# A change to a kernel

A Trainium2 kernel in raw Bass. Each change is traced through the code before it is run; then its result is given, and at the end why.

## The inputs

From the reference program:

~~~python
D_MODEL = 1024
BATCH = 1
SEQ = 256
DEPTH = 2
HEAD_DIM = 64
DIFF_HEADS = 4
DIFF_VDIM = 2 * HEAD_DIM
SB_HEADS = 8
DIFF_WIDTH = DIFF_HEADS * DIFF_VDIM
SB_WIDTH = SB_HEADS * HEAD_DIM
MIX_WIDTH = DIFF_WIDTH + SB_WIDTH
DIFF_QK = DIFF_HEADS * 2 * HEAD_DIM
SB_QK = SB_HEADS * HEAD_DIM
IN_WIDTH = 2 * DIFF_QK + DIFF_WIDTH + 2 * SB_QK + SB_WIDTH
Q_BLOCK = 128
PEER_HEADS = 8
N_KEYS = 128
N_EXPERTS = N_KEYS * N_KEYS
PEER_TOPK = 16
HALF_Q = 128
QUERY_DIM = 2 * HALF_Q
TOKEN_CHUNK = 128
DEEPNORM_ALPHA = (2.0 * DEPTH) ** 0.25
DEEPNORM_BETA = (8.0 * DEPTH) ** -0.25
LN_EPS = 1e-5
RMS_EPS = 1e-5
DH = 64
QBLK = 128
NSA_HEADS = 8
NSA_GROUPS = 2
NSA_R = NSA_HEADS // NSA_GROUPS
L_CMP = 32
D_CMP = 16
CMP_HIDDEN = 128
L_SLC = 64
N_SEL = 8
WINDOW = 512
MLA_HEADS = 4
MLA_NOPE = 64
MLA_ROPE = 32
MLA_V = 64
MLA_Q_LORA = 384
MLA_KV_LORA = 128
ROPE_THETA = 10000.0
FOX_HEADS = 4
XA_HEADS = 4
MEM_LEN = 256
D_FF = 4 * D_MODEL
T5_BUCKETS = 32
T5_MAX_DIST = 128
NEG = -1e30
def setup_inputs(seed=0):
    out = dict(first_inputs(seed))
    for name, value in second_inputs(seed + 1).items():
        if name != "x":
            out[name + "_2"] = value
    return out
def setup_inputs(seed=0):
    import zlib
    import numpy as np
    out = dict(_drawn_inputs(seed))
    spreads = {}
    factors = {'lam_q2': 3.022,
     'subln_g': 4.596,
     'cmp_pe_2': 7.113,
     'mla_q_norm_2': 8.0,
     'mla_kv_norm_2': 8.0}
    for name, (base, spread) in spreads.items():
        noise = np.random.default_rng([zlib.crc32(name.encode()), seed]).standard_normal(out[name].shape)
        drawn = base * np.exp(spread * noise) if base else spread * noise
        out[name] = __import__('jax').numpy.asarray(drawn.astype(out[name].dtype))
    for name, factor in factors.items():
        out[name] = (out[name] * factor).astype(out[name].dtype)
    return out
~~~

## The kernel

This version passes the check below. Parts that the changes do not touch are left out, as marked.

~~~python
import itertools
import math
from contextlib import ExitStack
import numpy as np
import concourse.bass as bass
from concourse import mybir
F32 = mybir.dt.float32
F32R = mybir.dt.float32r
U32 = mybir.dt.uint32
ALU = mybir.AluOpType
ACT = mybir.ActivationFunctionType
AX = mybir.AxisListType
P = 128
SEQ, D = 256, 1024
TT = SEQ // P
KC = D // P
LAYERS = 2
SLOTS = 4
TILE = 2048
NEG = -1e30
ALPHA = (2.0 * LAYERS) ** 0.25
HD = 64
# ... lines 23 to 26 left out
A_KEYS = A_LN1 + 1
A_WQ = A_KEYS + 1
A_EXP = A_WQ + 8
# ... lines 30 to 37 left out
B_GATE = B_CMP + 2
# ... lines 39 to 53 left out
BLK = 16
GATES = SEQ * P // 2
BF16 = mybir.dt.bfloat16
ARENA = GATES + BLK * 512 + 2 * TILE + 2 * KC * SEQ + 2 * (P + 4 * P // 2) * 4
EARLY = 12
# ... lines 59 to 78 left out
class Steps:
    def __init__(self, eng, sem, start, per_layer, layer):
        self.eng, self.sem, self.n = eng, sem, 0
        self.start, self.per_layer, self.layer = start, per_layer, layer
    def after(self, ins):
        self.n += 1
        ins.then_inc(self.sem, 1)
        self.eng.wait_ge(self.sem, self.layer * self.per_layer + (self.start + self.n))
# ... lines 87 to 89 left out
def program(nc, stream, x_in, consts, table, scratch, out):
    ctx = ExitStack()
    with ctx:
        def sb(name, shape, dt=F32):
            return ctx.enter_context(nc.sbuf_tensor(name, shape, dt))
        def sem(name):
            return ctx.enter_context(nc.semaphore(name))
        x = sb("x", [P, TT, D])
        xT = sb("xT", [P, KC, SEQ])
# ... lines 99 to 102 left out
        arena_at = nc.sbuf_base
# ... lines 104 to 115 left out
        ps = [ctx.enter_context(nc.psum_tensor(f"ps{i}", [P, 512], F32)) for i in range(8)]
# ... lines 117 to 125 left out
        x_h, x_l = part("x_h", KC, SEQ), part("x_l", KC, SEQ)
# ... lines 127 to 139 left out
        def room(n, start=None):
            if start is not None:
                at[0] = start
            at[0] += n
            assert at[0] <= ARENA
            return arena[:, at[0] - n:at[0]]
        def slot(k):
            return ring[:, k % SLOTS, :]
        def low_of(k):
            return ring_l[:, k % SLOTS, :]
        def chunks(k):
            return slot(k).rearrange("p (c n) -> p c n", c=KC)
        slot_full = [sem(f"slot_full{s}") for s in range(SLOTS)]
        tile_done = sem("tile_done")
        small_read = sem("small_read")
        loaded = sem("loaded")
        ln_var, ln_std, ln_x = sem("ln_var"), sem("ln_std"), sem("ln_x")
        acc_first, ln_half = sem("acc_first"), sem("ln_half")
        xt_mm, xt_ready = sem("xt_mm"), sem("xt_ready")
        dve_step = sem("dve_step")
        stored = sem("stored")
        PA, PB = A_TILES // SLOTS, B_TILES // SLOTS
        def arrived(eng, block, l, k, i=0):
            base = l * PA if block == 1 else l * PB + LAYERS * PA
            eng.wait_ge(slot_full[k % SLOTS], (base + i + (k // SLOTS + 1)) * 16)
        def finished(eng, block, l, k, i=0):
            base = l * A_TILES if block == 1 else l * B_TILES + LAYERS * A_TILES
            eng.wait_ge(tile_done, base + 4 * i + (k + 2))
        def up_features(w, src, bank):
            for fb in range(2):
                for c in range(KC):
                    last = nc.tensor.matmul(ps[bank][:, fb * SEQ:(fb + 1) * SEQ], w[:, c, fb * P:(fb + 1) * P],
                                            src[:, c, :], start=(c == 0), stop=(c == KC - 1))
            return last
# ... lines 174 to 180 left out
        def up_tokens(w, src, bank, n=256):
# ... lines 182 to 194 left out
        def down_by_tokens(tiles, first, ready=None):
# ... lines 196 to 212 left out
            for which in range(len(tiles)):
                some(1, 1, which).then_inc(tile_done, 1)
        def up_as_turned(pe, m, w, bank, release):
            for fb in range(2):
                for c in range(KC):
                    if fb == 0:
                        pe.wait_ge(xt_ready, 2 * KC * m + (KC + c + 1))
                    if fb == 1 and c == KC // 2:
                        release()
                    last = nc.tensor.matmul(ps[bank][:, fb * SEQ:(fb + 1) * SEQ], w[:, c, fb * P:(fb + 1) * P],
                                            xT[:, c, :], start=(c == 0), stop=(c == KC - 1))
            return last
        def norm_read(pe, n):
            pe.wait_ge(ln_x, n * TT + TT)
            pe.sem_inc(tile_done, 1)
# ... lines 228 to 237 left out
        def act_turned(act, m, tt, first, last, which=None):
            for c in range(first, last):
# ... lines 240 to 247 left out
                ins.then_inc(xt_ready, 1)
        def act_norm(act, n, which, other=None):
# ... lines 250 to 269 left out
        def dve_norm(dve, step, n, block, l, k, added):
# ... lines 271 to 304 left out
            for tt in range(TT):
                nc.vector.tensor_tensor(x[:, tt, :], x[:, tt, :], slot(k)[:, D:2 * D], ALU.add).then_inc(ln_x, 1)
        sc_first = sem("sc_first")
        sc_mm, sm_max, sm_exp, sm_p = sem("sc_mm"), sem("sm_max"), sem("sm_exp"), sem("sm_p")
        pt_mm, pt_ev, pv_mm = sem("pt_mm"), sem("pt_ev"), sem("pv_mm")
# ... lines 310 to 345 left out
        def act_units(act, base, units, fill_out=None, after=None):
            def exps(u):
# ... lines 348 to 350 left out
                klen = units[u]["keys"]
                for m in range(2):
                    last = nc.scalar.activation(E[:, u % 2, m, 0:klen], S[:, u % 2, m, 0:klen], ACT.Exp,
# ... lines 354 to 356 left out
            for u in range(len(units)):
# ... lines 358 to 364 left out
                n, maps = units[u]["keys"] // P, units[u]["turned"]
                nc.scalar.activation(PT[:, u % 2, 0:maps, 0:n, :],
                                     ps[6][:, :].rearrange("p (m k q) -> p m k q", m=2, k=2)[:, 0:maps, 0:n, :],
                                     ACT.Copy).then_inc(pt_ev, 1)
                if after is not None:
                    after(u)
        def dve_units(dve, step, base, units, scale_probs, after=None):
            def bias(u):
                w = units[u]
                klen = w["keys"]
# ... lines 375 to 381 left out
                elif w["minus"] is None:
# ... lines 383 to 385 left out
                else:
                    for m in range(2):
                        last = nc.vector.scalar_tensor_tensor(s[:, m, :], raw[:, m, :], w["minus"][m], w["table"][m],
                                                              ALU.subtract, ALU.add)
# ... lines 390 to 400 left out
        def plain_scale(unit, u, step):
            klen = unit["keys"]
# ... lines 403 to 411 left out
        S = room(1024).rearrange("p (u m k) -> p u m k", u=2, m=2)
# ... lines 413 to 430 left out
        cand = room(TT * 256).rearrange("p (t n) -> p t n", t=TT)
        cand2 = room(TT * 256).rearrange("p (t n) -> p t n", t=TT)
        best = room(TT * P).rearrange("p (t h n) -> p t h n", t=TT, h=8)
        pos = room(TT * P).bitcast(U32).rearrange("p (t h n) -> p t h n", t=TT, h=8)
        half_u = room(2 * P).bitcast(U32).rearrange("p (s h n) -> p s h n", s=2, h=8)
        half_f = room(2 * P).rearrange("p (s h n) -> p s h n", s=2, h=8)
        hot = room(8 * 256).rearrange("p (h n a) -> p h n a", h=8, a=16)
        chosen = room(TT * 3 * P).rearrange("p (t s k) -> p t s k", t=TT, s=3)
        gexp = room(TT * P).rearrange("p (t h n) -> p t h n", t=TT, h=8)
# ... lines 440 to 446 stand in the diff
            sem(n) for n in ("o_copied", "ms_ready", "ms_root", "o_scaled", "ot_mm", "mix_ready"))
        z_mm, z_kept, z_abs, z_exp, z_log, z_fail = (
            sem(n) for n in ("z_mm", "z_kept", "z_abs", "z_exp", "z_log", "z_fail"))
        z_sum, z_exp_in, z_w, z_pv, z_out = (sem(n) for n in ("z_sum", "z_exp_in", "z_w", "z_pv", "z_out"))
        keys_ready, wq_ev, key_mm, key_ev = sem("keys_ready"), sem("wq_ev"), sem("key_mm"), sem("key_ev")
        g_diff, g_exp, chosen_ready, sel_mm, sel_ev = (
            sem(n) for n in ("g_diff", "g_exp", "chosen_ready", "sel_mm", "sel_ev"))
        hot_ready, hot_mm, gate_ev = sem("hot_ready"), sem("hot_mm"), sem("gate_ev")
# ... lines 455 to 460 stand in the diff
            for h in range(4):
                off = 0 if qt else P
                t = alibi[:, h, off:256]
                diff_units.append(dict(keys=P * (qt + 1), qt=qt, h=h, table=[t, t], scale=1.0, minus=None, gate=None,
                                       turned=1))
        def diff_scores(w, m, out):
            part = slice(64 * m, 64 * m + 64)
            return nc.tensor.matmul(out, qk[part, w["h"], w["qt"] * P:(w["qt"] + 1) * P],
                                    qk[part, 4 + w["h"], 0:w["keys"]], start=True, stop=True)
        def diff_values(w, m, pt):
            if m:
                return diff_values.last
            n = w["keys"] // P
# ... lines 474 to 478 left out
        def diff_scale(unit, u, step):
            klen = unit["keys"]
# ... lines 481 to 485 left out
        def tile_chunks(t):
            return t.rearrange("p (c n) -> p c n", c=KC)
        def pe_up(pe, k, s, g, i, j, between=None):
            pe.wait_ge(lo_ready, 2 * s + 8 * i + (2 * j + 2))
            pe.wait_ge(u_act, g + 4 * i + (j + 1))
            uh, ul = tile_chunks(tile_h[:, j % 2, :]), tile_chunks(low_of(k + j))
            for fb in range(2):
                out = ps[4 + j % 2][:, fb * SEQ:(fb + 1) * SEQ]
                f = slice(fb * P, (fb + 1) * P)
                for c in range(KC):
                    nc.tensor.matmul(out, uh[:, c, f], x_h[:, c, :], start=(c == 0), stop=False)
                    nc.tensor.matmul(out, uh[:, c, f], x_l[:, c, :], start=False, stop=False)
                    ins = nc.tensor.matmul(out, ul[:, c, f], x_h[:, c, :], start=False, stop=(c == KC - 1))
                    if c == 2 and between is not None:
                        between(fb)
            ins.then_inc(tile_done, 1)
        def pe_up_block(pe, k, s, g, x_split):
            with pe.Fori(0, BLK // 4) as i:
                pe.wait_ge(xl_ready, x_split + 1)
                for j in range(4):
                    pe_up(pe, k, s, g, i, j)
        def pe_down_block(pe, k, s, g, first, last):
            def add(i, j, opens=False):
# ... lines 509 to 514 left out
                ins.then_inc(tile_done, 1)
            def products(j, b, tt, half, start=False, stop=False):
                t = slice(b * SEQ + tt * P, b * SEQ + (tt + 1) * P)
                wh, wl = w_hl[j % 2][:, 0, t], w_hl[j % 2][:, 1, t]
                out = ps[2 * tt + half][:, :]
                n = slice(b * D + half * 512, b * D + half * 512 + 512)
                vh, vl = tile_h[:, j % 2, n], low_of(k + j)[:, n]
                nc.tensor.matmul(out, wh, vh, start=start, stop=False)
                nc.tensor.matmul(out, wh, vl, start=False, stop=False)
                return nc.tensor.matmul(out, wl, vh, start=False, stop=stop)
            def add_last_two(i):
# ... lines 526 to 536 left out
                for half in range(2):
                    ins = products(2, 1, 1, half)
                    if half:
                        ins.then_inc(tile_done, 1)
# ... lines 541 to 544 left out
                ins.then_inc(tile_done, 1)
# ... lines 546 to 548 left out
            with pe.Fori(1 if first else 0, BLK // 4 - (1 if last else 0)) as i:
# ... lines 550 to 555 left out
        def pe_project(pe, kind, k, s, j, bank):
            pe.wait_ge(lo_ready, 2 * s + (2 * j + 2))
            wh, wl = tile_chunks(tile_h[:, j % 2, :]), tile_chunks(low_of(k + j))
            for a in range(2):
                part = slice(a * P, (a + 1) * P)
                out = ps[bank][:, a * SEQ:(a + 1) * SEQ]
                for c in range(KC):
                    if kind == "features":
                        three = ((wh[:, c, part], x_h[:, c, :]), (wh[:, c, part], x_l[:, c, :]),
                                 (wl[:, c, part], x_h[:, c, :]))
                    else:
                        three = ((x_h[:, c, part], wh[:, c, :]), (x_h[:, c, part], wl[:, c, :]),
                                 (x_l[:, c, part], wh[:, c, :]))
# ... lines 569 to 571 left out
        def act_high_half(act, k, j, hf):
            n = slice(1024 * hf, 1024 * hf + 1024)
            nc.scalar.activation(tile_h[:, j % 2, n], slot(k + j)[:, n], ACT.Copy).then_inc(hi_ready, 1)
        def dve_low_half(dve, k, s, j, hf):
            n = slice(1024 * hf, 1024 * hf + 1024)
            dve.wait_ge(hi_ready, 2 * s + (2 * j + hf + 1))
            nc.vector.tensor_tensor(low_of(k + j)[:, n], slot(k + j)[:, n], tile_h[:, j % 2, n].bitcast(F32),
                                    ALU.subtract).then_inc(lo_ready, 1)
        def act_high(act, block, l, k, i, j):
            arrived(act, block, l, k + j, i)
            finished(act, block, l, k + j - 2, i)
            for hf in range(2):
                n = slice(1024 * hf, 1024 * hf + 1024)
                nc.scalar.activation(tile_h[:, j % 2, n], slot(k + j)[:, n], ACT.Copy).then_inc(hi_ready, 1)
        def act_apply(act, block, l, k, i, j, func):
            finished(act, block, l, k + j, i)
            nc.scalar.activation(hbuf[:, bass.ds(4 * i + j, 1), :].rearrange("p o n -> p (o n)"),
                                 ps[4 + j % 2][:, :], func).then_inc(u_act, 1)
        def act_up_block(act, block, l, k, func, between=None, split=0):
            def part(i, first):
                for j in range(4):
# ... lines 593 to 598 left out
                    act_apply(act, block, l, k, i, j - 1, func)
            part(0, True)
            with act.Fori(1, BLK // 4) as i:
                part(i, False)
        def act_down_block(act, block, l, k, g, func, between=None):
            def part(i, first):
                for j in range(4):
# ... lines 606 to 609 left out
                    nc.scalar.activation(w_hl[j % 2][:, 0, :], hbuf[:, bass.ds(4 * i + j, 1), :].rearrange("p o n -> p (o n)"),
                                         ACT.Copy).then_inc(wh_ready, 1)
                    if first and j == 0:
                        act_apply(act, block, l, k - BLK, BLK // 4 - 1, 3, func)
            part(0, True)
            with act.Fori(1, BLK // 4) as i:
                part(i, False)
        def dve_low(dve, k, s, i, j):
            for hf in range(2):
                n = slice(1024 * hf, 1024 * hf + 1024)
                dve.wait_ge(hi_ready, 2 * s + 8 * i + (2 * j + hf + 1))
                nc.vector.tensor_tensor(low_of(k + j)[:, n], slot(k + j)[:, n], tile_h[:, j % 2, n].bitcast(F32),
                                        ALU.subtract).then_inc(lo_ready, 1)
        def dve_up_block(dve, k, s, between=None):
            with dve.Fori(0, BLK // 4) as i:
# ... lines 625 to 628 left out
        def dve_down_block(dve, k, s, g, factor, gates_built=None):
            with dve.Fori(0, BLK // 4) as i:
                if gates_built is not None:
                    dve.wait_ge(gate_ev, gates_built + 2)
                for j in range(4):
                    h = hbuf[:, bass.ds(4 * i + j, 1), :].rearrange("p o n -> p (o n)")
                    h2 = h.rearrange("p (b t) -> p b t", b=2)
                    dve.wait_ge(u_act, g + 4 * i + (j + 3))
                    nc.vector.tensor_tensor(h2, h2, factor(h2, i, j), ALU.mult).then_inc(u_prod, 1)
                    dve_low(dve, k, s, i, j)
                    dve.wait_ge(wh_ready, g + 4 * i + (j + 1))
                    nc.vector.tensor_tensor(w_hl[j % 2][:, 1, :], h, w_hl[j % 2][:, 0, :].bitcast(F32), ALU.subtract)\
                        .then_inc(u_w, 1)
        def act_split_x(act):
            nc.scalar.activation(x_h[:, :, :], xT[:, :, :], ACT.Copy).then_inc(xh_ready, 1)
        def dve_split_x(dve, n):
# ... lines 645 to 650 stand in the diff
            def small_and_norm_read():
                norm_read(pe, 2 * l)
                pe.wait_ge(small_read, l + 1)
                pe.sem_inc(tile_done, 1)
            arrived(pe, 1, l, A_PROJ)
            up_as_turned(pe, 2 * l, chunks(A_PROJ), 4, small_and_norm_read).then_inc(tile_done, 1)
            pe.wait_ge(xl_ready, 2 * l + 1)
            for j in range(1, 6):
                if j >= 4:
                    pe.wait_ge(proj_ev, l * 12 + (j - 3))
                pe_project(pe, "features" if j < 4 else "tokens", A_PROJ, l * SPLIT_A - 1, j,
                           4 + j % 4).then_inc(tile_done, 1)
            pe.wait_ge(proj_ev, l * 12 + 6)
            def proj_piece(u, part):
                at = 10 * u + 5 * part
                for n, m in (divmod(a, 16) for a in range(at, at + 5)):
                    k = A_PROJ + 6 + n
                    if m == 0:
                        arrived(pe, 1, l, k)
                        if n >= 3:
                            pe.wait_ge(proj_ev, l * 12 + 6 + (n - 2))
                    last = up_piece("features" if n < 4 else "tokens", chunks(k), xT, (7, 2, 3)[n % 3], m, m + 1)
                    if m == 15:
                        last.then_inc(tile_done, 1)
# ... lines 675 to 677 left out
            def sb_scores(h):
                part = slice(64 * (h % 2), 64 * (h % 2) + 64)
                q, kk = 8 + h // 2, 12 + h // 2
                bank = ps[4 + h % 4]
                if h >= 4:
                    pe.wait_ge(z_kept, l * 8 + (h - 3))
                nc.tensor.matmul(bank[:, 0:SEQ], qk[part, kk, 0:P], qk[part, q, :], start=True, stop=True)
                nc.tensor.matmul(bank[:, SEQ:SEQ + P], qk[part, kk, P:SEQ], qk[part, q, P:SEQ],
                                 start=True, stop=True).then_inc(z_mm, 1)
            def sb_sums(h):
# ... lines 688 to 690 left out
                f, bank = sb_l[:, h, :], ps[4 + h % 2]
                nc.tensor.matmul(bank[:, 0:SEQ], tri, f[:, 0:SEQ], start=True, stop=False)
                nc.tensor.matmul(bank[:, P:SEQ], ones, f[:, SEQ:SEQ + P], start=False, stop=True)
                nc.tensor.matmul(bank[:, SEQ:SEQ + P], tri, f[:, SEQ:SEQ + P], start=True,
                                 stop=True).then_inc(z_sum, 1)
            def sb_values(h):
                pe.wait_ge(z_w, l * 8 + (h + 1))
                bank = ps[6 + h // 2 % 2]
                part = slice(64 * (h % 2), 64 * (h % 2) + 64)
                if h % 2 == 0 and h >= 4:
                    pe.wait_ge(z_out, l * 4 + (h // 2 - 1))
                v = slice(512 + 64 * h, 512 + 64 * h + 64)
                w = sb_w[:, h % 2, :]
                nc.tensor.matmul(bank[part, 0:SEQ], vt[:, 0, v], w[:, 0:SEQ], start=True, stop=False)
                nc.tensor.matmul(bank[part, P:SEQ], vt[:, 1, v], w[:, SEQ:SEQ + P], start=False,
                                 stop=True).then_inc(z_pv, 1)
            def out_piece(j, first):
                w = slot(A_WO + j)
# ... lines 709 to 716 left out
            arrived(pe, 1, l, A_PROJ + 11)
            pe.wait_ge(o_copied, l * TT + 1)
            up_tokens(chunks(A_PROJ + 11), xT, 0).then_inc(tile_done, 1)
# ... lines 720 to 729 left out
            for h in range(8):
                if h % 4 == 0:
                    arrived(pe, 1, l, A_WO + h // 4)
                last = out_piece(h // 4, h % 4 * 2)
                if h % 4 == 3:
                    last.then_inc(tile_done, 1)
# ... lines 736 to 739 left out
            arrived(pe, 1, l, A_WO + 2)
            arrived(pe, 1, l, A_WO + 3)
            down_by_tokens([(slot(A_WO + 2), lambda i, tt: mixT[:, 4 + i, tt * P:(tt + 1) * P]),
                            (slot(A_WO + 3), lambda i, tt: mixT[:, 6 + i, tt * P:(tt + 1) * P])], False)
            pe_turn_x(pe, l * 2)
            def norm_and_keys_read():
                norm_read(pe, 2 * l + 1)
                pe.wait_ge(keys_ready, l + 1)
                pe.sem_inc(tile_done, 1)
            def key_scores(h):
                pe.wait_ge(wq_ev, l * 8 + (h + 1))
                if h >= 2:
                    pe.wait_ge(key_ev, l * 8 + (h - 1))
                for tt in range(TT):
                    for s in range(2):
                        hp = 2 * h + s
                        last = nc.tensor.matmul(ps[6 + h % 2][:, (2 * tt + s) * P:(2 * tt + s + 1) * P],
                                                q2[:, hp, tt * P:(tt + 1) * P], keys[:, hp * P:(hp + 1) * P],
# ... lines 758 to 783 stand in the diff
                for c in range(3):
                    last = nc.tensor.transpose(ps[tt][:, c * P:(c + 1) * P], chosen[:, tt, c, :], ident)
                last.then_inc(sel_mm, 1)
            def gate_rows(base, n, b):
                pe.wait_ge(hot_ready, base + n + (b + 1))
                pe.wait_ge(gate_ev, base + n + (b + 1))
                for t in range(8):
                    for g in range(3):
                        last = nc.tensor.matmul(ps[6 + b][:, t * HALF:(t + 1) * HALF], hot_b[b][:, t, :],
                                                hot_a[b][:, g, t, :], start=(g == 0), stop=(g == 2))
                last.then_inc(hot_mm, 1)
            base = l * (2 * GROUPS)
            late = GROUPS // (BLK - EARLY)
            for j in range(EARLY, BLK):
                arrived(pe, 1, l, A_EXP + j)
                pe.wait_ge(u_act, g + (j + 1))
                w = chunks(A_EXP + j)
                for n in range(late):
                    gate_rows(base + (j - EARLY) * late, n - n % 2, n % 2)
                    for m in range(16 * n // late, 16 * (n + 1) // late):
                        fb, c = divmod(m, KC)
                        last = nc.tensor.matmul(ps[4 + j % 2][:, fb * SEQ:(fb + 1) * SEQ], w[:, c, fb * P:(fb + 1) * P],
                                                xT[:, c, :], start=(c == 0), stop=(c == KC - 1))
                last.then_inc(tile_done, 1)
            k = A_EXP
# ... lines 809 to 811 left out
            with pe.Fori(0, BLK // 4) as i:
# ... lines 813 to 819 left out
        def act_block1(act, l):
            act.wait_ge(xt_ready, 4 * KC * l + 2 * KC)
# ... lines 822 to 824 left out
            nc.scalar.activation(elam, lamp, ACT.Exp).then_inc(lam_exp, 1)
            def proj_out(j, bank):
                finished(act, 1, l, A_PROJ + j)
                src = ps[bank][:, :].rearrange("p (a n) -> p a n", a=2)
                n = j % 6
                if n < 4:
                    to = 8 * (j // 6) + 2 * n
                    scale = HD ** -0.5 if n < 2 else 1.0
                    nc.scalar.activation(qk[:, to:to + 2, :], src, ACT.Copy, scale=scale).then_inc(proj_ev, 1)
                else:
                    c = 512 * (j // 6) + (n - 4) * 256
                    nc.scalar.activation(vt[:, :, c:c + 256], src, ACT.Copy).then_inc(proj_ev, 1)
# ... lines 837 to 847 left out
            for tt in range(TT):
                nc.scalar.activation(O[:, tt, :], ps[tt][:, :], ACT.Copy).then_inc(o_copied, 1)
# ... lines 850 to 853 left out
            def sb_out(pair):
                act.wait_ge(z_pv, l * 8 + (2 * pair + 2))
                nc.scalar.activation(mixT[:, 4 + pair, :], ps[6 + pair % 2][:, 0:SEQ], ACT.Copy).then_inc(z_out, 1)
            sb_abs(0)
            for pair in range(4):
# ... lines 859 to 862 left out
                nc.scalar.activation(e, e, ACT.Exp, scale=-1.0).then_inc(z_exp, 1)
# ... lines 864 to 870 left out
            for tt in range(TT):
                act.wait_ge(ot_mm, l * TT + (tt + 1))
                nc.scalar.activation(mixT[:, 0:4, tt * P:(tt + 1) * P],
                                     ps[2 + tt][:, :].rearrange("p (h q) -> p h q", h=4), ACT.Copy,
                                     scale=smA[:, A_SUBG - 256:A_SUBG - 255]).then_inc(mix_ready, 1)
            for h in range(8):
                act.wait_ge(z_exp_in, l * 8 + (h + 1))
                if h >= 2:
                    act.wait_ge(z_pv, l * 8 + (h - 1))
                nc.scalar.activation(sb_w[:, h % 2, :], sb_z[:, h, :], ACT.Exp).then_inc(z_w, 1)
                if h >= 2 and h % 2 == 0:
                    sb_out(h // 2 - 1)
            sb_out(3)
            arrived(act, 1, l, A_KEYS)
            nc.scalar.activation(keys, slot(A_KEYS), ACT.Copy).then_inc(keys_ready, 1)
            act_norm(act, l * 2, 0)
            def queries_out(h):
# ... lines 888 to 910 stand in the diff
                                     ps[tt][:, 0:3 * P].rearrange("p (s t) -> p s t", s=3).unsqueeze(3)
                                     .to_broadcast([P, 3, P, 2]), ACT.Copy).then_inc(sel_ev, 1)
            def gate_out(base, n, at, b):
                act.wait_ge(hot_mm, base + n + (b + 3))
                nc.scalar.activation(arena[:, bass.ds(at, 512)], ps[6 + b][:, :], ACT.Copy).then_inc(gate_ev, 1)
            base = l * (2 * GROUPS)
            late = GROUPS // (BLK - EARLY)
            for j in range(BLK - EARLY):
                with act.Fori(0, late // 2) as i:
                    for b in range(2):
                        gate_out(base + j * late, 2 * i, 1024 * i + (j * late + b) * 512, b)
                if j < BLK - EARLY - 1:
                    act_apply(act, 1, l, A_EXP, (EARLY + j) // 4, (EARLY + j) % 4, ACT.Gelu)
            k, g = A_EXP, l * PAIRS
            act_down_block(act, 1, l, k + BLK, g, ACT.Gelu)
            act_up_block(act, 1, l, k + 2 * BLK, ACT.Gelu)
            act_down_block(act, 1, l, k + 3 * BLK, g + BLK, ACT.Gelu)
# ... lines 928 to 930 left out
            act_up_block(act, 1, l, k + 4 * BLK, ACT.Gelu, second_half)
            act_down_block(act, 1, l, k + 5 * BLK, g + 2 * BLK, ACT.Gelu, second_half)
            act_up_block(act, 1, l, k + 6 * BLK, ACT.Gelu)
            act_down_block(act, 1, l, k + 7 * BLK, g + 3 * BLK, ACT.Gelu)
            act_norm(act, l * 2 + 1, 1)
        def dve_block1(dve, l):
            step = Steps(dve, dve_step, 0, DVE_A, l)
            arrived(dve, 1, l, A_SMALL)
            small = slot(A_SMALL)
            lq = small[:, 0:256].rearrange("p (a b n) -> p a b n", a=2, b=2)
            nc.vector.tensor_copy(smA[:, 0:4], small[:, A_SUBG:A_SUBG + 4])
            dve.wait_ge(xt_ready, 4 * KC * l + 2 * KC)
# ... lines 943 to 948 left out
            dve_split_x(dve, 2 * l)
# ... lines 950 to 952 left out
            step.after(nc.vector.tensor_tensor(neglam, elam[:, 1:2], elam[:, 0:1], ALU.subtract))
            step.after(nc.vector.tensor_tensor(neglam, neglam, smA[:, 1:2], ALU.subtract))
# ... lines 955 to 1032 left out
            for tt in range(TT):
                nc.vector.tensor_copy(topf[:, tt, :, :], topi[:, tt, :, :])
                nc.vector.tensor_tensor(gexp[:, tt, :, :], best[:, tt, :, :],
                                        best[:, tt, :, 0:1].to_broadcast([P, 8, 16]), ALU.subtract).then_inc(g_diff, 1)
            dve.wait_ge(g_diff, l * TT + TT)
            for tt in range(TT):
# ... lines 1039 to 1054 left out
                dve.wait_ge(g_exp, l * TT + (tt + 1))
                step.after(nc.vector.tensor_reduce(gsum, gexp[:, tt, :, :], AX.X, ALU.add))
                step.after(nc.vector.reciprocal(gsum, gsum))
                nc.vector.tensor_tensor(chosen[:, tt, 2, :].rearrange("p (h n) -> p h n", h=8), gexp[:, tt, :, :],
# ... lines 1059 to 1078 left out
            for tt in range(TT):
                t = slice(tt * P, (tt + 1) * P)
                g = ps[tt][:, 2 * P:3 * P]
                dve.wait_ge(sel_ev, l * TT + (tt + 1))
                g2 = g.unsqueeze(2).to_broadcast([P, P, 2])
                nc.vector.tensor_tensor(left[:, tt, :], g, selT[:, 2, t, 0], ALU.subtract)
                step.after(nc.vector.tensor_tensor(selT[:, 3, t, :], g2, selT[:, 2, t, :], ALU.subtract))
                step.after(nc.vector.tensor_tensor(selT[:, 4, t, :], left[:, tt, :].unsqueeze(2).to_broadcast([P, P, 2]),
                                                   selT[:, 3, t, :], ALU.subtract))
            carry_wait()
            base = l * (2 * GROUPS)
            with dve.Fori(0, GROUPS // 2) as i:
# ... lines 1091 to 1097 stand in the diff
            dve_up_block(dve, k + 2 * BLK, s + BLK)
            dve_down_block(dve, k + 3 * BLK, s + 2 * BLK, g + BLK, gate(2 * BLK))
            def second_half(i, j):
                for b in range(2):
                    if j == 0:
                        finished(dve, 1, l, k + 4 * BLK + b - 2)
                    one_hot(1, base + GROUPS, 8 * i + 2 * j, 64 * i + (16 * j + 8 * b), b)
            dve_up_block(dve, k + 4 * BLK, s + 3 * BLK, second_half)
            dve_down_block(dve, k + 5 * BLK, s + 4 * BLK, g + 2 * BLK, gate(0), base + 2 * GROUPS)
            dve_up_block(dve, k + 6 * BLK, s + 5 * BLK)
# ... lines 1108 to 1124 left out
        smB = room(TILE)
# ... lines 1126 to 1148 left out
        assert at[0] <= GATES + BLK * 512
        oT = room(8 * SEQ, GATES + BLK * 512).rearrange("p (b n) -> p b n", b=8)
        sq = room(TT * 512).rearrange("p (t n) -> p t n", t=TT)
        merged = room(8 * SEQ, GATES + BLK * 512 + 2 * TILE).rearrange("p (b n) -> p b n", b=8)
# ... lines 1153 to 1157 left out
        b_ev, b_rms, b_root, b_scaled, c_mm, c_ev = (
            sem(n) for n in ("b_ev", "b_rms", "b_root", "b_scaled", "c_mm", "c_ev"))
        q_mm, kv_mm, kv_ev, mla_ready, mt_mm, mt_ev = (
            sem(n) for n in ("q_mm", "kv_mm", "kv_ev", "mla_ready", "mt_mm", "mt_ev"))
        xb_ready, hid_act, kc_mm, kc_ev = sem("xb_ready"), sem("hid_act"), sem("kc_mm"), sem("kc_ev")
        f_y, f_log, f_ready, f_mm, f_cum = (sem(n) for n in ("f_y", "f_log", "f_ready", "f_mm", "f_cum"))
        g_sig, cs_mm, cs_max, cs_exp, cs_p, ct_mm, ct_ev = (
            sem(n) for n in ("g_sig", "cs_mm", "cs_max", "cs_exp", "cs_p", "ct_mm", "ct_ev"))
        ob_ev, sig_ready, br_used, fill_ev = (sem(n) for n in ("ob_ev", "sig_ready", "br_used", "fill_ev"))
        x_ev, xo_ev = sem("x_ev"), sem("xo_ev")
        t_mm, t_ev, t_out, t_in, t_flip, t_ready = (
            sem(n) for n in ("t_mm", "t_ev", "t_out", "t_in", "t_flip", "t_ready"))
# ... lines 1170 to 1178 left out
        def unit(kind, pair, qt, **more):
            n = P * (qt + 1)
            off = 0 if qt else P
            u = dict(kind=kind, pair=pair, qt=qt, keys=n, scale=1.0, minus=None, gate=None,
# ... lines 1183 to 1206 left out
                return nc.tensor.matmul(out, nq[part, pair, q], k[part, pair // 2, 0:w["keys"]], start=True, stop=True)
            if kind == "mla":
                h = 2 * pair + m
                return nc.tensor.matmul(out, mqT[0:96, h, q], mkT[0:96, h, 0:w["keys"]], start=True, stop=True)
# ... lines 1211 to 1213 left out
            nc.tensor.matmul(out, fq[part, pair, q], fk[part, pair, 0:w["keys"]], start=True, stop=False)
            last = nc.tensor.matmul(out, lfb[:, 0, h, :], cum[:, 0:w["keys"]], start=False, stop=(qt == 0))
# ... lines 1216 to 1218 left out
        def b_values(w, m, pt):
# ... lines 1220 to 1223 left out
            if kind in (1, 2):
                bank, v = pair, (lambda kt: vsw[:, kt, (kind - 1) * P + (pair // 2) * HD:][:, 0:HD])
            elif kind == "mla":
                bank, col, v = pair, col + SEQ, (lambda kt: mv2[:, kt, h, :])
            elif kind == "fox":
                bank, col, v = 2 + pair, col + SEQ, (lambda kt: fv[:, kt, h * HD:(h + 1) * HD])
            else:
                bank, v = pair, (lambda kt: xv[:, kt, h * HD:(h + 1) * HD])
# ... lines 1232 to 1241 left out
        def pe_block2(pe, l):
            norm = 2 * LAYERS + 3 * l
            def small_and_norm_read():
                norm_read(pe, norm)
                pe.wait_ge(small_read, LAYERS + l + 1)
                pe.sem_inc(tile_done, 1)
            arrived(pe, 2, l, B_PROJ)
            up_as_turned(pe, norm, chunks(B_PROJ), 4, small_and_norm_read).then_inc(tile_done, 1)
            pe.wait_ge(xl_ready, 2 * LAYERS + 2 * l + 1)
            for j in range(1, 11):
                if j >= 4:
                    pe.wait_ge(b_ev, l * 12 + (j - 3))
                pe_project(pe, "features" if j < 7 else "tokens", B_PROJ, LAYERS * SPLIT_A + l * SPLIT_B - 1, j, 4 + j % 4).then_inc(tile_done, 1)
            arrived(pe, 2, l, B_PROJ + 11)
            pe.wait_ge(b_ev, l * 12 + 8)
            up_tokens(chunks(B_PROJ + 11), xT, 7, 64).then_inc(tile_done, 1)
            pe.wait_ge(b_ev, l * 12 + 12)
            arrived(pe, 2, l, B_PAD)
            pe.sem_inc(tile_done, 1)
            pe.wait_ge(xb_ready, l + 1)
            for j in range(2):
# ... lines 1263 to 1268 left out
                last.then_inc(tile_done, 1)
# ... lines 1270 to 1321 left out
            def gate_run(at, count):
                for n, m in (divmod(a, 16) for a in range(at, at + count)):
                    c, fb = divmod(m, 2)
# ... lines 1325 to 1328 left out
                    wh, wl = tile_chunks(tile_h[:, n % 2, :]), tile_chunks(low_of(B_GATE + n))
# ... lines 1330 to 1335 left out
                    if m == 15:
                        last.then_inc(tile_done, 1)
# ... lines 1338 to 1345 left out
            for i in range(4):
# ... lines 1347 to 1357 left out
                last.then_inc(tile_done, 1)
            pe.wait_ge(br_used, l * 4 + 3)
            for j in range(2):
                arrived(pe, 2, l, B_MIX + j)
                down(slot(B_MIX + j), lambda i, tt: merged[:, 2 * j + i, tt * P:(tt + 1) * P], j == 0,
                     False).then_inc(tile_done, 1)
# ... lines 1364 to 1370 left out
            up_features(chunks(B_XK), chunks(B_MEM), 7).then_inc(tile_done, 1)
            pe_turn_x(pe, norm, [0])
            arrived(pe, 2, l, B_XV)
            up_tokens(chunks(B_XV), chunks(B_MEM), 0).then_inc(tile_done, 2)
# ... lines 1375 to 1377 left out
            up_as_turned(pe, norm + 1, chunks(B_XQ), 4, lambda: norm_read(pe, norm + 1)).then_inc(tile_done, 1)
# ... lines 1379 to 1386 left out
            pe.wait_ge(u_act, g + 1)
            up_as_turned(pe, norm + 2, chunks(B_MLP), 4, lambda: norm_read(pe, norm + 2)).then_inc(tile_done, 1)
            pe.wait_ge(xl_ready, 2 * LAYERS + 2 * l + 2)
# ... lines 1390 to 1397 left out
        def act_block2(act, l):
            dests = [nq[:, 0:2, :], nq[:, 2:4, :], kvc, ks, kw, fq, fk, vsw, fv, cqkv[:, :, 0:256], cqkv[:, :, 256:512],
                     misc]
            act.wait_ge(xt_ready, 6 * KC * l + (4 * LAYERS + 2) * KC)
# ... lines 1402 to 1422 left out
            nc.scalar.activation(fe, fa, ACT.Exp, scale=-1.0).then_inc(f_log, 1)
# ... lines 1424 to 1431 left out
            nc.scalar.activation(kcT[:, 0:2 * N_CMP], ps[6][:, 0:2 * N_CMP], ACT.Copy).then_inc(kc_ev, 1)
            nc.scalar.activation(vc[0:N_CMP, :], ps[7][0:N_CMP, 0:P], ACT.Copy).then_inc(kc_ev, 1)
            def gate_high(q):
                n, hf = divmod(q, 2)
# ... lines 1436 to 1440 left out
            for tt in range(TT):
# ... lines 1442 to 1444 left out
                nc.scalar.activation(mv2[:, tt, :, :], kv[:, :, HD:2 * HD], ACT.Copy).then_inc(kv_ev, 1)
            for tt in range(TT):
                act.wait_ge(cs_max, l * 2 + (tt + 1))
                s = cS[:, tt, :, 0:CN[tt]]
                nc.scalar.activation(s, s, ACT.Exp).then_inc(cs_exp, 1)
# ... lines 1450 to 1455 left out
            for tt in range(TT):
                for g in range(2):
                    act.wait_ge(ct_mm, l * 4 + (2 * tt + g + 1))
                    nc.scalar.activation(PcT[0:CN[tt], tt, 4 * g:4 * g + 4, :],
                                         ps[4 + 2 * tt + g][0:CN[tt], :].rearrange("p (h q) -> p h q", h=4),
                                         ACT.Copy).then_inc(ct_ev, 1)
            def gate_out(n):
                finished(act, 2, l, B_GATE + n)
                nc.scalar.activation(sig[:, n // 3, n % 3, :], ps[7][:, :], ACT.Copy).then_inc(fill_ev, 1)
            def heads_out(b):
                act.wait_ge(pv_mm, done_b + l * UNITS_B + (20, 20, 22, 24)[b])
                nc.scalar.activation(oT[:, 2 * b:2 * b + 2, :], ps[b][:, :].rearrange("p (a n) -> p a n", a=2),
                                     ACT.Copy).then_inc(ob_ev, 1)
# ... lines 1469 to 1487 left out
            def memory_out(i):
                finished(act, 2, l, (B_XK, B_XV)[i])
                nc.scalar.activation((xk, xv)[i], ps[(7, 0)[i]][:, :].rearrange("p (a n) -> p a n", a=2),
                                     ACT.Copy).then_inc(x_ev, 1)
# ... lines 1492 to 1497 left out
            for b in range(2):
                nc.scalar.activation(xo[:, b, :], ps[b][:, 0:SEQ], ACT.Copy).then_inc(xo_ev, 1)
            act_norm(act, norm + 1, 1)
            act.wait_ge(xt_ready, 2 * KC * norm + 6 * KC)
# ... lines 1502 to 1505 left out
        def dve_block2(dve, l):
            step = Steps(dve, dve_step, LAYERS * DVE_A, DVE_B, l)
            arrived(dve, 2, l, B_SMALL)
            dve.wait_ge(xt_ready, 6 * KC * l + (4 * LAYERS + 2) * KC)
# ... lines 1510 to 1557 left out
            for tt in range(TT):
# ... lines 1559 to 1575 left out
                nc.vector.tensor_tensor(q[:, :, HD:HD + 16], rt[:, 0, :, :], rt[:, 1, :, :], ALU.subtract)
                nc.vector.tensor_tensor(q[:, :, HD + 16:HD + 32], rt[:, 2, :, :], rt[:, 3, :, :], ALU.add)
                nc.vector.tensor_tensor(rk[:, tt, 0:16], rt[:, 4, 0, :], rt[:, 4, 1, :], ALU.subtract)
# ... lines 1579 to 1582 left out
            for tt in range(TT):
# ... lines 1584 to 1593 left out
                nc.vector.tensor_tensor(s, s, cmax[:, tt, :].unsqueeze(2).to_broadcast([P, 8, n]), ALU.subtract)\
# ... lines 1595 to 1606 left out
            gs = LAYERS * SPLIT_A + l * SPLIT_B + PROJ_B
            def gate_low(q):
                dve_low_half(dve, B_GATE, gs, q // 2, q % 2)
            def low_after(u):
# ... lines 1611 to 1613 left out
                elif u <= 19:
# ... lines 1615 to 1618 left out
            for i in range(4):
                finished(dve, 2, l, B_BR + i)
# ... lines 1621 to 1627 left out
            norm = 2 * LAYERS + 3 * l
# ... lines 1629 to 1631 left out
            dve_split_x(dve, 2 * LAYERS + 2 * l + 1)
            g, s = LAYERS * PAIRS + l * MLP_PAIRS, LAYERS * SPLIT_A + l * SPLIT_B - 1 + PROJ_B + GATE_B
            for j in range(1, 4):
                dve_low(dve, B_MLP, s, 0, j)
            with dve.Fori(1, BLK // 4) as i:
# ... lines 1637 to 1641 left out
        band_at = GATES + BLK * 512 + 2 * TILE
        band_in = arena[:, band_at:band_at + TILE]
        all_norms = 2 * LAYERS + 3 * LAYERS
        block = ctx.enter_context(nc.Block())
        @block.sync
        def _(sp):
# ... lines 1648 to 1650 left out
            for s in range(SLOTS):
                sp.dma_start(slot(s), stream[s, :, :]).then_inc(slot_full[s], 16)
            with sp.Fori(1, ALL_TILES // SLOTS) as g:
                for s in range(SLOTS):
                    sp.wait_ge(tile_done, 4 * g + (s - 2))
                    sp.dma_start(slot(s), stream[bass.ds(4 * g + s, 1), :, :].rearrange("o p n -> p (o n)"))\
                        .then_inc(slot_full[s], 16)
            for tt in range(TT):
                sp.wait_ge(ln_x, all_norms * TT + (tt + 1))
                sp.dma_start(out[tt * P:(tt + 1) * P, :], x[:, tt, :]).then_inc(stored, 16)
            sp.wait_ge(stored, 16 * TT)
        @block.gpsimd
        def _(pool):
            pool.wait_ge(t_ev, 1)
# ... lines 1665 to 1670 stand in the diff
        def _(act):
            act.sem_inc(u_act, 2)
            act.sem_inc(gate_ev, 2)
            act.wait_ge(t_mm, 1)
            nc.scalar.activation(bd[0:8, :], ps[0][0:8, 0:384], ACT.Copy).then_inc(t_ev, 1)
            for tt in range(TT):
                act_turned(act, 0, tt, 0, KC)
            with act.Fori(0, LAYERS) as l:
                act_block1(act, l)
            with act.Fori(0, LAYERS) as l:
                act_block2(act, l)
        @block.vector
        def _(dve):
# ... lines 1684 to 1687 left out
            with dve.Fori(0, LAYERS) as l:
# ... lines 1689 to 1695 left out
            with dve.Fori(0, LAYERS) as l:
                dve_block2(dve, l)
        @block.tensor
        def _(pe):
# ... lines 1700 to 1704 left out
            with pe.Fori(0, LAYERS) as l:
# ... lines 1706 to 1712 left out
            with pe.Fori(0, LAYERS) as l:
# ... lines 1714 to 1738 left out
    for tt in range(TT):
# ... lines 1740 to 1751 left out
def up_tiles(w):
    n = w.shape[1] // 256
    return w.reshape(KC, P, n, 256).transpose(2, 1, 0, 3).reshape(n, P, TILE)
def down_tiles(w):
    n = w.shape[0] // 256
    return w.reshape(n, 2, P, D).transpose(0, 2, 1, 3).reshape(n, P, TILE)
def blocked(out, up, dn):
# ... lines 1759 to 1838 left out
~~~

## The check

Each version is built for the chip and then run in the instruction-level simulator with its race detector on. The run must end, and the outputs must be finite and agree with the reference within bounds. A version can fail by a data race, a semaphore race, a deadlock, NaN or inf, wrong values, a read of memory that it has not written, or a refusal by the build. The simulator fills memory that was never written with NaN and refuses most reads of bytes that still belong to an earlier tile.

## Change 1, to the kernel above

~~~diff
--- before.py
+++ after.py
@@ -440,7 +440,7 @@
         gsum = room(8)
         left = room(TT * P).rearrange("p (t n) -> p t n", t=TT)
         assert at[0] <= GATES
-        keys = room(TILE, GATES + BLK * 512)
+        keys = room(TILE, GATES + BLK * 512 + 2 * TILE + 2 * KC * SEQ)
         proj_ev = sem("proj_ev")
         lam_sum, lam_exp = sem("lam_sum"), sem("lam_exp")
         o_copied, ms_ready, ms_root, o_scaled, ot_mm, mix_ready = (
@@ -455,6 +455,13 @@
         u_act, u_prod, wh_ready, u_w = sem("u_act"), sem("u_prod"), sem("wh_ready"), sem("u_w")
         hi_ready, lo_ready, xh_ready, xl_ready = sem("hi_ready"), sem("lo_ready"), sem("xh_ready"), sem("xl_ready")
         hot_rows = sem("hot_rows")
+        eh_ready, el_ready = sem("eh_ready"), sem("el_ready")
+        FIRST_WQ = 2
+        AHEAD = 8 - FIRST_WQ + EARLY
+        early_h = [nc.alloc_sbuf_tensor_at(f"early_h{b}", [P, TILE], F32R,
+                                           offset=arena_at + 4 * (GATES + BLK * 512 + (b - 1) * TILE)) for b in range(3)]
+        def early_tile(n):
+            return (A_WQ + FIRST_WQ + n) if n < 8 - FIRST_WQ else (A_EXP + n - (8 - FIRST_WQ))
         alibi = cs[:, CONST["alibi"]].rearrange("p (h k) -> p h k", h=4)
         diff_units = []
         for qt in range(TT):
@@ -645,6 +652,37 @@
             dve.wait_ge(xh_ready, n + 1)
             nc.vector.tensor_tensor(x_l[:, :, :], xT[:, :, :], x_h[:, :, :].bitcast(F32), ALU.subtract)\
                 .then_inc(xl_ready, 1)
+        def pe_early(pe, l, n, bank):
+            k = early_tile(n)
+            wh, wl = tile_chunks(early_h[n % 3][:, :]), tile_chunks(low_of(k))
+            for fb in range(2):
+                out, f = ps[bank][:, fb * SEQ:(fb + 1) * SEQ], slice(fb * P, (fb + 1) * P)
+                for c in range(KC):
+                    if c % 4 == 0 and fb == 0:
+                        pe.wait_ge(el_ready, l * (2 * AHEAD) + (2 * n + c // 4 + 1))
+                    nc.tensor.matmul(out, wh[:, c, f], x_h[:, c, :], start=(c == 0), stop=False)
+                    nc.tensor.matmul(out, wh[:, c, f], x_l[:, c, :], start=False, stop=False)
+                    last = nc.tensor.matmul(out, wl[:, c, f], x_h[:, c, :], start=False, stop=(c == KC - 1))
+            last.then_inc(tile_done, 1)
+        def act_early_high(act, l, n):
+            k = early_tile(n)
+            arrived(act, 1, l, k)
+            if n >= 3:
+                finished(act, 1, l, early_tile(n - 3))
+            for hf in range(2):
+                part = slice(1024 * hf, 1024 * hf + 1024)
+                nc.scalar.activation(early_h[n % 3][:, part], slot(k)[:, part], ACT.Copy).then_inc(eh_ready, 1)
+        def pool_early_lows(pool, l):
+            pool.wait_ge(xh_ready, 2 * l + 2)
+            nc.gpsimd.tensor_tensor(x_l[:, :, :], xT[:, :, :], x_h[:, :, :].bitcast(F32), ALU.subtract)\
+                .then_inc(xl_ready, 1)
+            for n in range(AHEAD):
+                k = early_tile(n)
+                for hf in range(2):
+                    part = slice(1024 * hf, 1024 * hf + 1024)
+                    pool.wait_ge(eh_ready, l * (2 * AHEAD) + (2 * n + hf + 1))
+                    nc.gpsimd.tensor_tensor(low_of(k)[:, part], slot(k)[:, part], early_h[n % 3][:, part].bitcast(F32),
+                                            ALU.subtract).then_inc(el_ready, 1)
         GROUPS = SEQ // 8
         GROUPS_PER_UP = GROUPS // BLK
         def pe_block1(pe, l):
@@ -758,26 +796,28 @@
                                                 start=True, stop=True)
                 last.then_inc(key_mm, 1)
             for h in range(8):
-                arrived(pe, 1, l, A_WQ + h)
+                if h == FIRST_WQ:
+                    pe.wait_ge(xl_ready, 2 * l + 2)
                 if h >= 2:
                     pe.wait_ge(wq_ev, l * 8 + (h - 1))
-                up = up_features(chunks(A_WQ + h), xT, 4 + h % 2) if h else \
-                    up_as_turned(pe, 2 * l + 1, chunks(A_WQ), 4, norm_and_keys_read)
-                up.then_inc(tile_done, 1)
-                if h:
+                if h >= FIRST_WQ:
+                    pe_early(pe, l, h - FIRST_WQ, 4 + h % 2)
+                else:
+                    arrived(pe, 1, l, A_WQ + h)
+                    up = up_features(chunks(A_WQ + h), xT, 4 + h % 2) if h else \
+                        up_as_turned(pe, 2 * l + 1, chunks(A_WQ), 4, norm_and_keys_read)
+                    up.then_inc(tile_done, 1)
+                if h < 3:
+                    key_scores(h)
+                elif h > 3:
                     key_scores(h - 1)
             key_scores(7)
             g = l * PAIRS
             s = l * SPLIT_A + PROJ_A
-            def plain_up(i, j):
-                k = A_EXP + j
-                arrived(pe, 1, l, k, i)
-                pe.wait_ge(u_act, g + 4 * i + (j + 1))
-                up_features(chunks(k), xT, 4 + j % 2).then_inc(tile_done, 1)
-            with pe.Fori(0, EARLY // 4) as i:
-                pe.wait_ge(wq_ev, l * 8 + 8)
-                for j in range(4):
-                    plain_up(i, j)
+            pe.wait_ge(wq_ev, l * 8 + 8)
+            for j in range(EARLY):
+                pe.wait_ge(u_act, g + (j + 1))
+                pe_early(pe, l, 8 - FIRST_WQ + j, 4 + j % 2)
             pe.wait_ge(key_ev, l * 8 + 8)
             for tt in range(TT):
                 pe.wait_ge(chosen_ready, l * TT + (tt + 1))
@@ -888,23 +928,31 @@
                 finished(act, 1, l, A_WQ + h)
                 nc.scalar.activation(q2[:, 2 * h:2 * h + 2, :], ps[4 + h % 2][:, :].rearrange("p (a n) -> p a n", a=2),
                                      ACT.Copy).then_inc(wq_ev, 1)
-            queries_out(0)
-            for h in range(8):
-                if h < 7:
-                    queries_out(h + 1)
+            def scores_out(h):
                 act.wait_ge(key_mm, l * 8 + (h + 1))
                 nc.scalar.activation(sc[:, :, 2 * h:2 * h + 2, :],
                                      ps[6 + h % 2][:, :].rearrange("p (t s n) -> p t s n", t=TT, s=2),
                                      ACT.Copy).then_inc(key_ev, 1)
+            act.wait_ge(xt_ready, 4 * KC * l + 4 * KC)
             act_split_x(act)
-            with act.Fori(0, 2) as i:
-                for j in range(4):
-                    act_apply(act, 1, l, A_EXP, i, j, ACT.Gelu)
-            for tt in range(TT):
-                act.wait_ge(g_diff, l * TT + (tt + 1))
-                nc.scalar.activation(gexp[:, tt, :, :], gexp[:, tt, :, :], ACT.Exp).then_inc(g_exp, 1)
-            for j in range(EARLY - 8):
-                act_apply(act, 1, l, A_EXP, 2, j, ACT.Gelu)
+            act_early_high(act, l, 0)
+            for h in range(8):
+                if h >= 1:
+                    act_early_high(act, l, h)
+                queries_out(h)
+                if h < 3:
+                    scores_out(h)
+                elif h > 3:
+                    scores_out(h - 1)
+            scores_out(7)
+            for j in range(EARLY):
+                if 8 + j < AHEAD:
+                    act_early_high(act, l, 8 + j)
+                act_apply(act, 1, l, A_EXP, j // 4, j % 4, ACT.Gelu)
+                if j == EARLY - 3:
+                    for tt in range(TT):
+                        act.wait_ge(g_diff, l * TT + (tt + 1))
+                        nc.scalar.activation(gexp[:, tt, :, :], gexp[:, tt, :, :], ACT.Exp).then_inc(g_exp, 1)
             for tt in range(TT):
                 act.wait_ge(sel_mm, l * TT + (tt + 1))
                 nc.scalar.activation(selT[:, 0:3, tt * P:(tt + 1) * P, :],
@@ -1091,7 +1139,6 @@
                 for b in range(2):
                     one_hot(0, base, 2 * i, 16 * i + 8 * b, b)
             k, g, s = A_EXP, l * PAIRS, l * SPLIT_A + PROJ_A
-            dve_split_x(dve, 2 * l + 1)
             def gate(first):
                 return lambda h, i, j: gates[:, :, bass.ds(8 * i + (first + 2 * j), 2)].rearrange("p t b -> p b t")
             dve_down_block(dve, k + BLK, s, g, gate(0), base + GROUPS)
@@ -1665,6 +1712,8 @@
             pool.dma_start(scratch[:, :], bd[0:8, :]).then_inc(t_out, 16)
             pool.wait_ge(t_out, 16)
             band = bass.AP(tensor=scratch.tensor, offset=0, ap=[[1, P], [384, 8], [1, 256]])
+            for l in range(LAYERS):
+                pool_early_lows(pool, l)
             pool.wait_ge(tile_done, (LAYERS - 1) * A_TILES + (A_EXP + 7 * BLK + 1))
             pool.dma_start(band_in.rearrange("p (h k) -> p h k", h=8), band).then_inc(t_in, 16)
         @block.scalar
~~~

### Trace

1. Hunks in order.
- `keys` moves from arena word `GATES + BLK * 512` to `GATES + BLK * 512 + 2 * TILE + 2 * KC * SEQ`.
- New semaphores `eh_ready` and `el_ready`; three F32R tiles `early_h` placed over the arena; `early_tile(n)`.
- New `pe_early`, `act_early_high`, `pool_early_lows`. Pool now makes `x_l` and the low halves, raising `xl_ready` and `el_ready`.
- PE: query tiles 2 to 7 and the first `EARLY` expert tiles become three-product matmuls on banks 4 and 5; the `key_scores` order changes.
- ACT: `act_split_x` moves ahead of the queries, high halves are interleaved, the `gexp` exponentials move to `j == 9`.
- DVE loses `dve_split_x(dve, 2 * l + 1)`.
- Pool calls `pool_early_lows` for both layers before the band load.

2. Space. GATES = 16384 words, BLK*512 = 8192, 2*TILE = 4096, 2*KC*SEQ = 4096, tail = 2*(128+256)*4 = 3072. ARENA = 35840. The new `keys` spans 32768..34816, inside the assert. `early_h0` spans words 22528..24576, `early_h1` 24576..26624, `early_h2` 26624..28672. Arena size is unchanged, so no space refusal follows.

3. Does `keys` meet a live user of the tail? By size the tail looks like the one-hot buffers: per `b`, 512 words for `hot_b` and 1024 for the rest. Their declarations are left out. One-hots of layer l are built after `dve.wait_ge(sel_ev, ...)`. `sel_ev` follows `sel_mm`, and those PE transposes stand after `key_scores(7)` and a wait on `key_ev, l * 8 + 8`, so every read of `keys` has ended. In layer 1, ACT rewrites `keys` after its own layer-0 `gate_out` calls, which wait on `hot_mm`. On the visible users this overlay is ordered.

4. Does `early_h0` collide with `hbuf`? If `hbuf` fills the 8192 words after GATES, `early_h0` is its slots 12 to 15. Early gelus write slots 0 to 11. Slot 12 is written by `act_apply` with `EARLY + j`, which ACT issues after the early loop. That loop's last `act_apply` waits for `finished` on A_EXP+11, which is n = 17, so all early PE reads are over. The last user of `early_h0` is n = 15. The collision question closes at that `finished`.

5. `early_h1` and `early_h2` match the 2*TILE region that `tile_h` appears to use. The earlier `pe_project` readers are finished through `proj_out`'s `finished`. The later writer, `act_down_block`, follows the step 4 wait. Attention buffers on this region would be dead, since `act_norm(act, l * 2, 0)` follows the output product. The allocations at 413 to 430, including `q2`, are left out, so no overlap with `q2` is shown or claimed.

6. `early_h` reuse. At n = 3, ACT does `finished(act, 1, l, early_tile(0))` before rewriting buffer 0. That PE tile waited `el_ready` 2n+1 at c = 0 and 2n+2 at c = 4, so Pool's two reads of the buffer precede it, and `tile_done` sits on the last matmul. The Trainium skill's tensor-engine page says matmuls complete in program order. Middle trip n = 9: buffer 0, tile A_EXP+3, waiting on n = 6 (A_EXP+0). Last, n = 17: buffer 2, waiting on n = 14. Layer 1 starts at `el_ready` 36, which matches 2*18 increments.

7. Are half tiles covered? Chunks are 256 wide, so `c` 0..3 is words 0..1023 and `c` 4..7 the rest. Both halves are awaited under `fb == 0`, and `fb == 1` comes later. PE needs no separate `eh_ready` wait, because Pool waits on it before the matching `el_ready`.

8. Ring slots. `low_of(k)` is rewritten by Pool only after ACT's copy of that half. Whether `ring_l` aliases `ring` is left out, yet either case is ordered: Pool's element-for-element subtraction reads and writes the same positions as `dve_low` does, and the refill waits `tile_done` at 4g+s-2, four tiles back.

9. `x_h` and `x_l`. ACT waits `xt_ready >= 4KC*l + 4KC`: the initial turn gives 2KC and each norm 2KC, so after norm 2l the total is 2KC(2l+2), which agrees. Pool waits `xh_ready >= 2l+2`, the second split of layer l, reads `xT` and `x_h`, writes `x_l`, raises `xl_ready`. PE waits `2l+2` at h = 2, before its first `pe_early`. The old readers of `x_h` and `x_l` ended with projection 5, and ACT had passed their `finished`.

10. `xl_ready` now has two incrementers, DVE and Pool. Could the second come before the first? DVE's increment 2l+1 must be seen by PE before `pe_project`, whose outputs ACT copies before the second split. DVE's next increment needs a later split, after ACT has consumed tiles needing Pool's `xl_ready`. Values are reached in one order, so this semaphore-race question closes.

11. Deadlock, first trips. `act_early_high(0)` needs WQ+2, hence WQ-2 (the norm tile) released. PE releases it inside `up_as_turned` for WQ0, given `ln_x` and `keys_ready`, both raised without ACT's new code. Then `queries_out(0)`, PE `key_scores(0)` on `wq_ev` 1, `scores_out(0)`. h = 1: WQ+3 needs the keys tile, released. h = 2: WQ+4 needs WQ0 done; PE runs `pe_early(0)`, then `key_scores(2)`.

12. Middle. h = 3: ACT needs WQ+5 (WQ1 done) and n = 0 done; PE runs WQ3 and no scores. h = 4: ACT needs n = 1 (WQ3) done; PE runs WQ4, then `key_scores(3)` on `wq_ev` 4; ACT's `queries_out(4)` needs only the tile, then `scores_out(3)`. h = 7: ACT needs n = 4, which is WQ6, already copied out. All eight `key_scores` match eight `scores_out` in the same order.

13. Experts. j = 0: ACT copies n = 8 (needs n = 5, WQ7), PE runs n = 6 at `u_act >= g+1`, covered by the initial `sem_inc(u_act, 2)`. j = 2 needs `g+3`, so bank 4 has been emptied by apply 0. j = 9: ACT makes n = 17, applies 9, then waits `g_diff`. In the printed lines DVE's selection depends on key scores already evacuated, and PE's `chosen_ready` wait comes later. No cycle appears.

14. Removed DVE split: the value 2l+2 is supplied by Pool, and later `pe_up_block` waits see the same count. `hi_ready` and `lo_ready` are untouched by early tiles, so `s` keeps its base.

15. Pool legality. All its operands are SBUF, none PSUM, over 128 partitions, with fp32 inputs and F32R outputs. The Trainium skill lists GPSIMD elementwise `tensor_tensor`; it does not say anything against an F32R result. Consecutive Pool instructions here share no bytes, so the lack of a barrier between Q7 cores is harmless. The band load is queued behind both layers' early work, which ends before A_EXP+7*BLK, so `t_in` is not starved.

16. PSUM: `pe_early` runs its two column groups in sequence inside a bank, so the second `start` does not cut an open group. Banks 4 and 5 are gated by `wq_ev` and `u_act`, banks 6 and 7 by `key_ev`.

17. Weighing: no fault follows from the printed code. The riskiest access is `early_h0` over the tail of `hbuf`, closed by the `finished` inside the last early `act_apply`. Remaining doubt is the unseen arena layout and the F32R write on Pool. The forecast is a pass.

Verdict before the run: it passes the check (chance of passing: 79 in 100).

### Result

The version passed the check. It also gave the right result on a Trainium2 chip.

## Why change 1 passed

A near version failed with a data race:

~~~text
RaceCondition: Single-core race (core 0)
READ(xT) without proper synchronization with prior op WRITE(xT) which is Activation instruction #103, but this READ is only synchronized with Activation instructions through #102.
Prior Instruction I-572 : ACT Activation out=[dt.float32@xT_set+1536:[[2048, 128], [1, 128]]] in=[dt.float32@ps5_set+256:[[512, 128], [1, 128]], dt.float32@gb_set+14:[[48, 128], [1, 1]], dt.float32@gb_set+6:[[48, 128], [1, 1]], 0] func=ActivationFunctionType.Identity  update:S[xt_ready]++1
[cut]
~~~

From that version to this one:

~~~diff
--- before.py
+++ after.py
@@ -934,4 +934,5 @@
                                      ps[6 + h % 2][:, :].rearrange("p (t s n) -> p t s n", t=TT, s=2),
                                      ACT.Copy).then_inc(key_ev, 1)
+            act.wait_ge(xt_ready, 4 * KC * l + 4 * KC)
             act_split_x(act)
             act_early_high(act, l, 0)
~~~

The easiest place to break is the early split of `xT`. ACT writes `xT` in `act_turned`, each instruction raising `xt_ready`, and soon afterwards reads all of it in `act_split_x`.

In the kernel before, `act_split_x` stood after the key-score loop. ACT had waited on `key_mm` there, and PE had passed `pe.wait_ge(xt_ready, 2 * KC * m + (KC + c + 1))` for every `c`, so the read was ordered through PE. The change moves the split ahead of every `queries_out` and loses that path.

The replacement is `act.wait_ge(xt_ready, 4 * KC * l + 4 * KC)`. With KC = 8 it is 32 for layer 0: 16 from the initial turn and 16 from the norm. For layer 1 it is 64.

The near version lacks only this line. Its message names the write: an `Identity` activation into `xT` at +1536, which is `c` = 6 of the first token half, raising `xt_ready`. The reader is not named; it is likely `act_split_x`.

The message states the rule: the read was synchronized with ACT only through #102, not #103. The Trainium skill's VectorE page also warns that a same-engine read-after-write needs a semaphore, and includes a ScalarE accumulator case. The near version on a chip: not run.

The trace in hindsight. Step 9 decided it: it recounted the `xt_ready` total as 2KC(2l+2), equal to the wait's 4KC*l + 4KC. It checked the value but did not say that the wait is indispensable because writer and reader both sit on ACT, and step 17 named `early_h0` over `hbuf` as the riskiest access instead.

Steps 3, 4 and 5 rested on left-out declarations (one-hot buffers, `hbuf`, `tile_h`, `q2`), with sizes inferred. The pass settles those overlaps for these runs, and settles the F32R write on Pool left open in step 15; the chip run also gave the right result.

To carry over. When an instruction is moved earlier past waits on another engine, check whether those waits were also what ordered it after its own engine's writes, and, if so, that a wait that covers those writes (such as one on the writer's semaphore with the full count) or an explicit drain replaces them.
